# A change to a kernel

A Trainium2 kernel in Tile for eight cores. Each change is traced through the code before it is run; then its result is given, and at the end why.

## The inputs

From the reference program:

~~~python
D_MODEL = 1024
BATCH = 1
SEQ = 256
DEPTH = 2
MIX_A = 512
SGU_GROUPS = 4
SGU_DG = MIX_A // SGU_GROUPS
CHUNK = 128
N_Q_HEADS = 8
N_KV_HEADS = 2
HEAD_DIM = 64
GQ = N_Q_HEADS // N_KV_HEADS
MIX_B = N_Q_HEADS * HEAD_DIM
MIX_WIDTH = MIX_A + MIX_B
WINDOW = 128
BLOCK = 128
N_BUCKETS = 32
MAX_DISTANCE = 128
D_FF = 2816
IN_COLS = 2 * MIX_A + MIX_B + 2 * N_KV_HEADS * HEAD_DIM
EPS = 1e-6
NEG_INF = -1e30
kernel_name = "hybrid_sgu_swa_macaron_encoder"
_drawn_inputs = setup_float32
def setup_float32(seed: int = 0) -> dict:
    key = jax.random.key(0)
    ks = jax.random.split(key, 20)
    f = jnp.float32
    nrm = lambda k, shape, scale: jax.random.normal(k, shape, f) * scale
    gain = lambda k, shape: 1.0 + 0.05 * jax.random.normal(k, shape, f)
    return {
        "x": jax.random.normal(ks[0], (BATCH, SEQ, D_MODEL), f),
        "ffn1_norm": gain(ks[1], (DEPTH, D_MODEL)),
        "ffn1_w_in": nrm(ks[2], (DEPTH, D_MODEL, 2 * D_FF), D_MODEL ** -0.5),
        "ffn1_w_out": nrm(ks[3], (DEPTH, D_FF, D_MODEL), D_FF ** -0.5),
        "mix_norm": gain(ks[4], (DEPTH, D_MODEL)),
        "w_mix_in": nrm(ks[5], (DEPTH, D_MODEL, IN_COLS), D_MODEL ** -0.5),
        "sgu_norm": gain(ks[6], (DEPTH, MIX_A)),
        "sgu_w": nrm(ks[7], (DEPTH, SGU_GROUPS, CHUNK, CHUNK), 0.5 * CHUNK ** -0.5),
        "sgu_b": gain(ks[8], (DEPTH, SGU_GROUPS, CHUNK)),
        "q_norm": gain(ks[9], (DEPTH, HEAD_DIM)),
        "k_norm": gain(ks[10], (DEPTH, HEAD_DIM)),
        "sink": nrm(ks[11], (DEPTH, N_Q_HEADS), 0.5),
        "rel_bias": nrm(ks[12], (N_BUCKETS, N_Q_HEADS), 0.5),
        "w_mix_out": nrm(ks[13], (DEPTH, MIX_WIDTH, D_MODEL), MIX_WIDTH ** -0.5),
        "ffn2_norm": gain(ks[14], (DEPTH, D_MODEL)),
        "ffn2_w_in": nrm(ks[15], (DEPTH, D_MODEL, 2 * D_FF), D_MODEL ** -0.5),
        "ffn2_w_out": nrm(ks[16], (DEPTH, D_FF, D_MODEL), D_FF ** -0.5),
    }
def setup_float32(seed=0):
    import zlib
    import numpy as np
    out = dict(_drawn_inputs(seed))
    spreads = {}
    factors = {'sgu_norm': 3.929, 'q_norm': 8.0, 'k_norm': 8.0, 'sink': 8.0}
    for name, (base, spread) in spreads.items():
        noise = np.random.default_rng([zlib.crc32(name.encode()), seed]).standard_normal(out[name].shape)
        drawn = base * np.exp(spread * noise) if base else spread * noise
        out[name] = __import__('jax').numpy.asarray(drawn.astype(out[name].dtype))
    for name, factor in factors.items():
        out[name] = (out[name] * factor).astype(out[name].dtype)
    return out
def setup_inputs():
    return {k: jnp.asarray(v).astype(jnp.bfloat16) for k, v in setup_float32(0).items()}
~~~

## The kernel

This version passes the check below. Parts that the changes do not touch are left out, as marked.

~~~python
import math
import ml_dtypes
import numpy as np
from concourse import mybir
import concourse.bass as bass
BF = mybir.dt.bfloat16
HF = mybir.dt.float16
F32 = mybir.dt.float32
A = mybir.AluOpType
AF = mybir.ActivationFunctionType
AX = mybir.AxisListType
ET = mybir.EngineType
G8 = [list(range(8))]
ALL = ("core_a", "core_b", "hbm")
D = 1024
EPS = 1e-6
GC = math.sqrt(2.0 / math.pi)
EHI = float(ml_dtypes.bfloat16(EPS / D))
ELO = float(ml_dtypes.bfloat16(EPS / D - EHI))
# ... lines 20 to 26 stand in the diff
        "sgu_norm": (None, ALL),
        "sgu_w": (None, ("core_a", "core_b"), None, None),
        "sgu_b": (None, ("core_a", "core_b"), None),
        "sink": (None, ALL),
        "rel_bias": (None, ALL),
    }
def _bucket(rel):
# ... lines 34 to 48 left out
def kernel(tc, ins, outs):
    nc = tc.nc
    PE, V, S, P = nc.tensor, nc.vector, nc.scalar, nc.gpsimd
    x, out = ins["x"], outs[0]
    const_d = nc.inline_tensor(_consts(), name="k_consts")
    vskew = nc.dram_tensor("vskew", [128, 512], BF, kind="Internal")
    with (
        tc.sbuf_pool(name="wp", bufs=1) as wp,
        tc.sbuf_pool(name="rp", bufs=1) as rp,
        tc.sbuf_pool(name="sb", bufs=1) as sb,
        tc.sbuf_pool(name="sb2", bufs=2) as sb2,
# ... lines 60 to 72 stand in the diff
        idhalf = wp.tile([128, 128], HF, name="idhalf")
        identf = wp.tile([128, 128], F32, name="identf")
        ident2 = wp.tile([128, 128], F32, name="ident2")
        ones = wp.tile([128, 128], BF, name="ones")
        onesh = wp.tile([128, 64], HF, name="onesh")
        blk = wp.tile([128, 128], BF, name="blk")
        ehi = wp.tile([8, 128], BF, name="ehi")
        elo = wp.tile([8, 128], BF, name="elo")
        eps1 = wp.tile([128, 1], F32, name="eps1")
        eps2 = wp.tile([128, 1], F32, name="eps2")
        xa = [wp.tile([128, 1024], BF, name=f"xa{h}") for h in range(2)]
# ... lines 84 to 96 stand in the diff
        gqr = wp.tile([2, 64], BF, name="gqr")
        gkr = wp.tile([2, 64], BF, name="gkr")
        gqk2 = wp.tile([2, 2, 64], F32, name="gqk2")
        gqkc = wp.tile([128, 2], F32, name="gqkc")
        gs = wp.tile([128, 2, 64], BF, name="gs")
        snk = wp.tile([128, 2], BF, name="snk")
        relc = wp.tile([33, 1], BF, name="relc")
        bias = [[wp.tile([128, 258], BF, name=f"bias{l}{h}") for h in range(2)] for l in range(2)]
        vb16 = wp.tile([128, 512], BF, name="vb16")
        wz = vb16
        zz = [wp.tile([128, 256], HF, name=f"zz{h}") for h in range(2)]
        mk = wp.tile([1, 1], F32, name="mk")
        wq = []
        def pbank(shape, dt, name, tag):
            n = 2048 // (4 if dt == F32 else 2)
            t = ps.tile([128, n], dt, name=name, tag=tag)
            v = t[0 : shape[0], 0 : math.prod(shape[1:])]
            return v if len(shape) == 2 else v.rearrange("p (a b) -> p a b", b=shape[2])
        def dep(a, b):
            tc.add_manual_dep(a.ins, b.ins.name, mybir.DependencyInfo(mybir.DependencyClass.Sync, mybir.DependencyReason.DATA), reason="pace")
        def release(us, inst=None):
            while wq and us >= wq[0][0] - 0.05:
                c, fn = wq.pop(0)
                us -= c
                i = fn()
                if inst is not None:
                    dep(i, inst)
        def ld_in(f, l):
            w = ins[f"ffn{f}_w_in"][l, :, :]
            def one(t, o, c):
                return 1.08, lambda: nc.sync.dma_start(out=t[f, l][:, 4 * c : 4 * c + 4, :], in_=w[512 * c : 512 * c + 512, bass.ds(pid * 352 + o, 352)].rearrange("(r p) c -> p r c", p=128))
            wq.extend([one(wg, 0, 0), one(wg, 0, 1), one(wu, 2816, 0), one(wu, 2816, 1)])
# ... lines 129 to 134 stand in the diff
                    s = w[:, bass.ds(pid * 128, 128)].rearrange("(r q) d -> r q d", q=352)[:, 128 * k : 128 * k + n, :].rearrange("r p d -> p r d")
# ... lines 136 to 142 stand in the diff
            offs = [1024 + 64 * pid, 1536 + 64 * (pid // 4), 64 * pid, 512 + 64 * pid, 576 + 64 * pid - 128 * (pid % 2), 1664 + 64 * (pid // 4)]
            def one(i, o):
                return 0.73, lambda: nc.sync.dma_start(out=wm[l][:, :, 64 * i : 64 * i + 64], in_=w[:, bass.ds(o, 64)].rearrange("(r p) c -> p r c", p=128))
            wq.extend(one(i, o) for i, o in enumerate(offs))
            v = ins["w_mix_out"][l, :, :]
            for i in range(2):
                wq.append((0.73, lambda i=i: nc.sync.dma_start(out=wmo[l][:, i, :, :], in_=v[512 * i : 512 * i + 512, :].rearrange("(r p) d -> p r d", p=64))))
        with tc.manual_schedule(engines={ET.PE, ET.DVE, ET.Activation, ET.Pool, ET.SP}):
            ld_in(1, 0)
            ld_out(1, 0)
            ld_mix(0)
            for f, l in ((2, 0), (1, 1)):
                ld_in(f, l)
                ld_out(f, l)
            ld_mix(1)
            ld_in(2, 1)
            ld_out(2, 1)
            S.dma_start(out=xa[0][:], in_=x[0, 0:128, :])
            S.dma_start(out=grow[0:8, :], in_=ins["ffn1_norm"][0, :].rearrange("(s p) -> s p", p=128))
# ... lines 162 to 172 stand in the diff
            P.dma_start(out=relc[0:32, :], in_=ins["rel_bias"][:, :])
            P.dma_start(out=grow[9:11, :], in_=ins["mix_norm"][:, :])
            P.dma_start(out=grow[11:13, :], in_=ins["ffn2_norm"][:, :])
            P.dma_start(out=gqr[:], in_=ins["q_norm"][:, :])
            P.dma_start(out=gkr[:], in_=ins["k_norm"][:, :])
            V.memset(wz[:], 0.0)
# ... lines 179 to 192 left out
            P.tensor_scalar(out=ident2[:], in0=identf[:], scalar1=2.0, scalar2=None, op0=A.mult)
            V.tensor_scalar(out=idhalf[:], in0=identf[:], scalar1=0.5, scalar2=None, op0=A.mult)
            with tc.collective(replica_groups=G8, shared_outs=shared, sems=len(shared)) as cc:
                sem_i = [0]
                def xchg(dst, src, **kw):
                    s = cc.sems[sem_i[0]]
                    sem_i[0] += 1
                    inc = cc.remote_dma_broadcast_einops(dst, src, remote_sem=s, **kw)
                    cc.wait_inc(s, inc, acquire=[dst])
                def a2a(dst, src):
                    xchg(dst[:], src[:], rearrange="R p S f -> S p R f")
                def mark():
                    return P.memset(mk[:], 0.0)
                def ag(dst, src, pat="R p f -> S p R f"):
                    xchg(dst[:], src[:], repeat=pat)
                xin, rows, ss0 = [None, None], [None, None], [None, None]
                xold, xg = [None, None], [None, None]
                xin0 = [wp.tile([128, 8, 128], HF, name=f"xin0{h}") for h in range(2)]
                def init_half(h):
                    pts = [pbank([128, 4, 128], BF, name=f"pt{h}{c}", tag=(("o0", "o1"), ("t", "g"))[h][c]) for c in range(2)]
                    if h == 0:
                        pgc = pbank([128, 8], BF, name="pgc", tag="st")
                        PE.transpose(pgc[:], grow[0:8, :], ident[0:8, 0:8])
                        V.tensor_copy(gcol[:, 0:8], pgc[:])
                    for r in range(8):
                        PE.transpose(pts[r // 4][:, r % 4, :], xa[h][:, 128 * r : 128 * r + 128], ident[:])
                    sq = sb.tile([128, 1024], BF, name="sq0", tag="po0")
                    ss0[h] = sb.tile([128, 1], F32, name="ss0", tag=f"ss0{h}")
                    S.activation(sq[:], xa[h][:], AF.Square, accum_out=ss0[h][:])
                    if h:
                        for r in range(4, 8):
                            S.activation(xin0[h][:, r, :], pts[1][:, r - 4, :], AF.Copy, scale=gcol[:, r : r + 1])
                    for c in range(2 - h):
                        V.tensor_tensor(out=xin0[h][:, 4 * c : 4 * c + 4, :], in0=pts[c][:], in1=gcol[:, 4 * c : 4 * c + 4].unsqueeze(2).to_broadcast([128, 4, 128]), op=A.mult)
                    xin[h] = xin0[h]
                pend = [[], []]
                def warm(tag, n, c=512):
                    t = pbank([128, 512], F32, name="warm", tag=tag)
                    for _ in range(n):
                        PE.matmul(t[:, 0:c], ident[:], wz[:, 0:c], start=True, stop=True)
                NEXT = {9: 11, 11: 8, 8: 10, 10: 12}
                def flush(h, n=9):
                    for _ in range(n):
                        if pend[h]:
                            pend[h].pop(0)()
                def bc_mm(h, o):
                    if rows[h] is None:
                        PE.matmul(o, ss0[h][:].to_broadcast([128, 128]), identf[:], start=True, stop=True)
                    else:
                        PE.matmul(o, ones[0:8, :], rows[h][:], start=True, stop=True)
                def rstd1(src, name, scale, eps):
                    t = sb.tile([128, src.shape[-1]], F32, name="ln" + name, tag="ln" + name)
                    S.activation(t[:], src, AF.Ln, scale=scale, bias=eps[:])
                    return t
                def rstd2(o, t):
                    S.activation(o, t[:], AF.Exp, scale=-0.5)
                def rstd(o, src, name, scale, eps):
                    rstd2(o, rstd1(src, name, scale, eps))
                def ffn_norm(h):
                    pbc = pbank([128, 128], F32, name="pbc", tag="st")
                    bc_mm(h, pbc[:])
                    ibc = sb2.tile([128, 128], HF, name="ibc", tag=f"ibc{h}")
                    rstd(ibc[:], pbc[:], "bc", 1.0 / D, eps1)
# ... lines 256 to 282 stand in the diff
                            ibc = ffn_norm(h)
# ... lines 284 to 298 stand in the diff
                    uu = sb.tile([128, 3, 128], HF, name="uu", tag="uu")
                    hh = sb2.tile([128, 3, 128], HF, name="hh", tag="hh")
                    rn = (128, 128, 96)
                    pgs = (pg[:, 0, :], pg[:, 1, :], pg2[:])
                    pus = (pu[:, 0, :], pu1[:] if send else pu[:, 1, :], pu2[:])
                    def at(t, i):
                        return t[0 : rn[i], i, :]
                    def e(i):
                        S.activation(at(ee, i), at(gg, i), AF.Exp, scale=-1.0)
                    def n(i):
                        S.activation(at(ee, i), at(ee, i), AF.Ln, bias=1.0)
                    def g(i):
                        S.activation(at(sl, i), at(ee, i), AF.Exp, scale=-1.0)
                    def u(i):
                        V.tensor_tensor(out=at(uu, i), in0=pus[i], in1=ibc[0 : rn[i], :], op=A.mult)
                    def w(i):
                        V.tensor_tensor(out=at(sl, i), in0=at(sl, i), in1=at(gg, i), op=A.mult)
                    def o(i):
                        V.tensor_tensor(out=at(hh, i), in0=at(sl, i), in1=at(uu, i), op=A.mult)
                        if send:
                            send(i, at(hh, i))
                    for i in range(3):
                        V.tensor_tensor(out=at(gg, i), in0=pgs[i], in1=ibc[0 : rn[i], :], op=A.mult)
                    for fn, i in ((e, 0), (e, 1), (n, 0), (e, 2), (g, 0), (n, 1), (n, 2), (g, 1), (g, 2)):
                        fn(i)
                    for fn, i in ((w, 0), (u, 0), (u, 1), (o, 0), (w, 1), (mid, 3), (o, 1), (mid, 2), (u, 2), (w, 2), (o, 2)):
                        fn(i)
                    return hh
                def ffn_out(h, f, l, st, mid):
                    hh = hhs[h]
                    w = wo[f, l]
                    o0 = pbank([128, 4, 128], F32, name="o0", tag="o0")
                    o1 = pbank([128, 4, 128], F32, name="o1", tag="o1")
                    for k in range(3):
                        n = (128, 128, 96)[k]
                        for d in range(8):
                            o = (o0, o1)[d // 4]
                            PE.matmul(o[:, d % 4, :], w[0:n, k, 128 * d : 128 * d + 128], hh[0:n, k, :], start=(k == 0 and d % 4 == 0), stop=(k == 2 and d % 4 == 3))
                        if k == 1:
                            mid()
                    po = sb.tile([128, 8, 128], HF, name="po", tag=f"po{h}")
# ... lines 340 to 353 stand in the diff
                    return sq
                def stats(h, st, sq, gi):
                    xn = xold[h]
                    prow = pbank([1, 128], F32, name="prow", tag="st")
                    PE.matmul(prow[:], ones[:, 0:1], sq[:], start=True, stop=True)
                    row = sb.tile([1, 128], BF, name="row", tag=f"row{h}")
                    S.activation(row[:], prow[:], AF.Copy)
                    ag(rs[st][h], row, "R p f -> S (R p) f")
                    if h == 1 and st in (0, 1, 3, 4):
                        release(4.8 if st in (0, 3) else 3.8, mark())
                    if h == 0 and st in (1, 4):
                        release(1.1, mark())
                    if gi != 12:
                        ng = NEXT[gi]
                        xg[h] = sb2.tile([128, 128], F32, name="xgn", tag=f"xg{h}")
                        P.tensor_scalar(out=xg[h][:], in0=xn[:], scalar1=gcol[:, ng : ng + 1], scalar2=None, op0=A.mult)
                    xin[h], rows[h] = rg[st][h], rs[st][h]
                def reduce_to_next(h, st, gi):
                    box = []
                    def part1():
                        red = pbank([128, 128], F32, name="red", tag="red")
                        for s in range(8):
                            PE.matmul(red[:], idhalf[:], ra[st][h][:, s, :], start=(s == 0), stop=(s == 7))
                        box.append(red)
                    return [part1, lambda: finish_half(h, st, box[0], gi), lambda: box.append(next_x(h, box[0])), lambda: stats(h, st, box[1], gi)]
# ... lines 379 to 381 left out
                def do_ffn(f, l, st, gi, extra=()):
                    for h in range(2):
                        flush(h)
                        hhs[h] = ffn_in(h, f, l, lambda n: flush(1 - h, 1) if len(pend[1 - h]) == n else None)
                        if extra:
                            extra.pop(0)()
                        ffn_out(h, f, l, st, lambda: flush(1 - h))
# ... lines 389 to 397 stand in the diff
                        flush(h)
                        if bcs[h] is None:
                            bcs[h] = ffn_norm(h) if h else None
                        ffn_in(h, f, l, ibc=bcs[h], send=lambda i, t, h=h: xchg(rh[i][h][:], t, repeat="R p f -> S p R f"))
                        if h == 0:
                            bcs[1] = ffn_norm(1)
                        fin[h] = pbank([128, 128], F32, name="fin", tag=("o0", "o1")[h])
                        PE.matmul(fin[h][:], xold[h][:], ident2[:], start=True, stop=False)
                    for h in range(2):
                        red = fin[h]
                        for k in range(3):
                            for r in range(8):
                                PE.matmul(red[:], rh[k][h][:, r, :], w[0 : (128, 128, 96)[k], k, r, :], start=False, stop=(k == 2 and r == 7))
                        xs = sb.tile([128, 128], BF, name="xsf", tag=f"xsf{h}")
                        ev = V.tensor_scalar(out=xs[:], in0=red[:], scalar1=0.5, scalar2=None, op0=A.mult)
                        ag(rg[st][h], xs)
                    for h in range(2):
                        i = nc.sync.dma_start(out=out[0, 128 * h : 128 * h + 128, :], in_=rg[st][h][:].rearrange("p a b -> p (a b)"))
                        if h == 0:
                            dep(i, ev)
                def do_mix(l, st, gi):
                    pqk, pz, pzu, pss, sm, sqk, qkT, vbt, iv, ibc, pexp, den, psc, red = ([None] * 2 for _ in range(14))
                    tt, sg, yy, rv = ([None] * 2 for _ in range(4))
# ... lines 421 to 423 left out
                    def head_mm(h, i):
                        if i:
                            bc_mm(h, sm[h][:, 0:128])
                        else:
                            PE.matmul(sm[h][:, 128:129], rows[h][:], ones[0:8, 0:1], start=True, stop=True)
# ... lines 429 to 432 left out
                    def head_ex(h, i):
                        if i:
                            ibc[h] = sb.tile([128, 128], HF, name="ibcm", tag=f"ibc{h}")
# ... lines 436 to 439 left out
                    def pqk_mm(h):
                        pqk[h] = pbank([128, 128], F32, name="pqk", tag=("g", "u")[h])
                        pz[h] = pbank([128, 192], F32, name="pz", tag=("u2", "t")[h])
                        pzu[h] = pbank([64, 128], F32, name="pzu", tag=("t", "u2")[h])
                        sm[h] = pbank([128, 132], F32, name="sm", tag=("o0", "o1")[h])
                        pss[h] = pbank([128, 128], F32, name="pss", tag=("o1", "o0")[h])
                        for r in range(8):
                            PE.matmul(pqk[h][:, 0:128], wm[l][:, r, 0:128], xin[h][:, r, :], start=(r == 0), stop=(r == 7))
                        sqk[h] = sb.tile([128, 128], BF, name="sqk", tag=f"sqk{h}")
                        S.activation(sqk[h][:], pqk[h][:, 0:128], AF.Square)
                    def pss_mm(h, i):
                        q = pss[h]
                        if i:
                            PE.matmul(q[:], blk[:], sqk[h][:], start=False, stop=True)
                        else:
                            PE.matmul(q[:], ehi[:], rows[h][:], start=True, stop=False)
                            PE.matmul(q[:], elo[:], rows[h][:], start=False, stop=False)
                    def pz_mm(h, c):
                        for r in range(4 * c, 4 * c + 4):
                            PE.matmul(pz[h][:, 0:192], xin[h][:, r, :], wm[l][:, r, 192:384], start=(r == 0), stop=(r == 7))
# ... lines 460 to 500 left out
                    def ssv(h):
                        y = yy[h]
                        ssvs[h] = sb.tile([128, 1], F32, name="ssv", tag=f"ssv{h}")
                        junk = sb.tile([128, 128], BF, name="junk", tag="junk")
                        V.scalar_tensor_tensor(out=junk[:], in0=y[:, 0:128], scalar=1.0, in1=y[:, 0:128], op0=A.mult, op1=A.mult, accum_out=ssvs[h][:])
# ... lines 506 to 508 left out
                    def vn(h):
                        vns[h] = sb.tile([128, 64], HF, name="vn", tag=f"vn{h}")
                        V.scalar_tensor_tensor(out=vns[h][:], in0=yy[h][:, 0:64], scalar=rv[h][:], in1=gs[:, l, :], op0=A.mult, op1=A.mult)
                    psgs = [None] * 2
                    def gate_b(h):
                        psg = psgs[h] = pbank([64, 128], F32, name="psg", tag="st")
                        PE.matmul(psg[:], ones[0:1, 0:64], brow[:, l, :], start=True, stop=False)
                    def gate_w(h):
                        PE.matmul(psgs[h][:], vns[h][:], wsT[l][:], start=False, stop=True)
                    def gate2(h):
                        cs = sb.tile([64, 128], HF, name="cs", tag=f"cs{h}")
                        V.tensor_tensor(out=cs[:], in0=psgs[h][:], in1=yy[h][0:64, 128:256], op=A.mult)
                        ag(rcs[st][h], cs)
                    def att_b(h):
                        psc[h] = pbank([128, 257], F32, name="psc", tag=("red", "g")[h])
                        PE.matmul(psc[h][:], ident[:], bias[l][h][:, 0:257], start=True, stop=False)
                    def scores(h, bs):
                        for b in bs:
                            PE.matmul(psc[h][:, 128 * b : 128 * b + 128], qkT[h][:, 0, :], qkT[b][:, 1, :], start=False, stop=(b == 1))
                    def att_m(h):
                        nm = nms[h] = sb.tile([128, 1], F32, name="nm", tag=f"nm{h}")
                        V.tensor_reduce(out=nm[:], in_=psc[h][:], axis=AX.X, op=A.min)
                    def att_e(h):
                        nm = nms[h]
                        pexp[h] = sb.tile([128, 257], HF, name="pexp", tag=f"pexp{h}")
                        den[h] = sb.tile([128, 1], F32, name="den", tag=f"den{h}")
                        S.activation(pexp[h][:], psc[h][:], AF.Exp, bias=nm[:], scale=-1.0, accum_out=den[h][:])
                    rdens = [None, None]
                    rb, pdg, ppT, pT, pao = [None] * 2, [None] * 2, [None] * 2, [None] * 2, [None] * 2
                    def att_x(h):
                        ppT[h] = pbank([128, 2, 128], HF, name="ppT", tag=("t", "u")[h])
                        for b in range(2):
                            PE.transpose(ppT[h][:, b, :], pexp[h][:, 128 * b : 128 * b + 128], identh[:])
                    def att_t(h):
                        pT[h] = sb.tile([128, 2, 128], HF, name="pT", tag=f"pT{h}")
# ... lines 544 to 547 left out
                    def att_d(h):
                        rden = rdens[h]
                        pdg[h] = sb.tile([128, 128], HF, name="pdg", tag=f"pdg{h}")
                        V.tensor_scalar(out=pdg[h][:], in0=identh[:], scalar1=rden[:], scalar2=None, op0=A.mult)
                    def att_b2(h):
                        pr = pbank([64, 128], F32, name="pr", tag=("red", "g")[h])
                        PE.matmul(pr[:], onesh[:], pdg[h][:], start=True, stop=True)
                        rb[h] = sb.tile([64, 128], HF, name="rb", tag=f"rb{h}")
                        S.activation(rb[h][:], pr[:], AF.Copy)
                    def att_p(h):
                        pao[h] = pbank([64, 128], F32, name="pao", tag=("o0", "o1")[h])
                        for b in range(2):
                            PE.matmul(pao[h][:], vbt[b][:], pT[h][:, b, :], start=(b == 0), stop=(b == 1))
                    def att_o(h):
                        ca = sb.tile([64, 128], HF, name="ca", tag=f"ca{h}")
                        V.tensor_tensor(out=ca[:], in0=pao[h][:], in1=rb[h][:], op=A.mult)
                        ag(rca[st][h], ca)
                    def mout(h, i):
                        if red[h] is None:
                            red[h] = pbank([128, 128], F32, name="redm", tag=("red", "o1")[h])
                            first = True
                        else:
                            first = False
                        src = (rcs, rca)[i][st][h]
                        for r in range(8):
                            PE.matmul(red[h][:], wmo[l][:, i, r, :], src[:, r, :], start=(first and r == 0), stop=(not first and r == 7))
                    def tail(h):
                        box = []
                        return [lambda: finish_half(h, st, red[h], gi), lambda: box.append(next_x(h, red[h])), lambda: stats(h, st, box[0], gi)]
                    flush(0)
                    pqk_mm(0)
                    pz_mm(0, 0)
                    head_mm(0, 0)
                    head_ln(0, 0)
                    pss_mm(0, 0)
                    pss_mm(0, 1)
                    nrm(0)
                    head_mm(0, 1)
# ... lines 586 to 589 left out
                    flush(1, 3)
# ... lines 591 to 594 left out
                    flush(1)
# ... lines 596 to 603 left out
                    warm("st", 1)
# ... lines 605 to 609 left out
                    warm("st", 1)
# ... lines 611 to 635 left out
                    warm("o0", 1)
                    att_x(0)
                    warm("o0", 1)
# ... lines 639 to 648 left out
                    warm("o1", 3)
# ... lines 650 to 673 left out
                    pend[0] = tail(0)
                    flush(0, 2)
# ... lines 676 to 680 left out
                    flush(0)
                    warm("u2", 2)
                    pend[1] = [lambda: mout(1, 0)] + tail(1)
                    late.append(1)
                pset = []
                def setup_res():
                    for i in range(2):
                        V.scalar_tensor_tensor(out=gqk2[:, i, :], in0=gqr[:], scalar=-0.125, in1=gkr[:], op0=A.mult, op1=A.mult)
                    init_half(1)
                    pv = pbank([128, 512], F32, name="pv", tag="st")
                    PE.matmul(pv[:], relc[:].to_broadcast([33, 128]), cst[:], start=True, stop=True)
                    S.activation(vb16[:], pv[:], AF.Copy, scale=-1.0)
                    P.dma_start(out=vskew[:, :], in_=vb16[:])
                    def rest():
                        px = pbank([128, 528], BF, name="px", tag="red")
                        for h in range(2):
                            PE.transpose(px[:, 128 * h : 128 * h + 128], xo[h][:], ident[:])
                        PE.transpose(px[:, 512:525], grow[:], ident[0:13, 0:13])
                        for l in range(2):
                            PE.transpose(px[:, 256 + 128 * l : 384 + 128 * l], wsn[:, l, :], ident[:])
                        pq = pbank([128, 2], F32, name="pq", tag="u2")
                        PE.transpose(pq[:], gqk2[:].rearrange("l a b -> l (a b)"), identf[0:2, 0:2])
                        for h in range(2):
# ... lines 704 to 709 stand in the diff
                        for h in range(2):
                            xg[h] = sb2.tile([128, 128], F32, name=f"xg{h}", tag=f"xg{h}")
                            P.tensor_scalar(out=xg[h][:], in0=xold[h][:], scalar1=gcol[:, 9:10], scalar2=None, op0=A.mult)
                        for l in range(2):
                            for h in range(2):
                                P.tensor_scalar(out=bias[l][h][:, 256:257], in0=snk[:, l : l + 1], scalar1=-1.0, scalar2=None, op0=A.mult)
                        for h in range(2):
                            P.dma_start(out=bias[0][h][:, 0:256], in_=bass.AP(vskew, 255 - 128 * h, [[511, 128], [1, 256]]))
                    pset.append(rest)
                def setup_mix():
                    pset[0]()
                warm("red", 4)
                init_half(0)
# ... lines 723 to 735 stand in the diff
~~~

## The check

Each version is built for the chip and then run in the instruction-level simulator with its race detector on. The run must end, and the outputs must be finite and agree with the reference within bounds. A version can fail by a data race, a semaphore race, a deadlock, NaN or inf, wrong values, a read of memory that it has not written, or a refusal by the build. The simulator fills memory that was never written with NaN and refuses most reads of bytes that still belong to an earlier tile. Tile gives a tile its slot at its first write; tiles of one tag take their slots in the order in which the code first writes them, while other ready work may be reordered; a deadlock over slots is found when the kernel is built. The race detector takes semaphore waits and drains, with what follows from them, as order. Queue order serves between TensorE's matmuls and transposes, except in the row-tile case below; on another engine it does not order a compute instruction's write after an earlier compute instruction's read, whatever the distance. It also counts as data races, when nothing orders them, two engines on one PSUM bank and 32-partition quadrant, reads included; two matmuls from different row tiles of one tiling mode into one bank and quadrant; and two Pool instructions in which different Q7 cores both read or both write the same 16 partitions, the cores being counted from each operand's start partition. A wait on an engine's compute instruction covers its earlier compute instructions. Most reads of SBUF or PSUM bytes last written under another tensor's name are refused, padding included.

## Change 1, to the kernel above

~~~diff
--- before.py
+++ after.py
@@ -20,7 +20,7 @@
 FF = ((1, 0), (2, 0), (1, 1), (2, 1))
 def input_shard_spec():
     return {
-        "ffn1_w_out": (None, ALL, None),
+        "ffn1_w_out": (None, None, ALL),
         "w_mix_out": (None, None, ALL),
         "mix_norm": (None, ALL),
         "ffn2_norm": (None, ALL),
@@ -60,13 +60,14 @@
         tc.psum_pool(name="ps", bufs=1) as ps,
     ):
         pid = nc.sync.partition_id()
-        ra = {s: [rp.tile([128, 8, 128], HF, name=f"ra{s}{h}") for h in range(2)] for s in (0, 2, 3)}
+        ra = {s: [rp.tile([128, 8, 128], HF, name=f"ra{s}{h}") for h in range(2)] for s in (2,)}
         rcs = {s: [rp.tile([64, 8, 128], HF, name=f"rcs{s}{h}") for h in range(2)] for s in (1, 4)}
         rca = {s: [rp.tile([64, 8, 128], HF, name=f"rca{s}{h}") for h in range(2)] for s in (1, 4)}
-        rh = [[rp.tile([(128, 128, 96)[k], 8, 128], HF, name=f"rh{k}{h}") for h in range(2)] for k in range(3)]
+        rhs = {s: [[rp.tile([(128, 128, 96)[k], 8, 128], HF, name=f"rh{s}{k}{h}") for h in range(2)] for k in range(3)] for s in (0, 3, 5)}
+        rh = rhs[5]
         rg = [[rp.tile([128, 8, 128], HF if s < 5 else BF, name=f"rg{s}{h}") for h in range(2)] for s in range(6)]
         rs = [[rp.tile([8, 128], BF, name=f"rs{s}{h}") for h in range(2)] for s in range(5)]
-        shared = [t[:] for grp in (*ra.values(), *rcs.values(), *rca.values(), *rh, *rg, *rs) for t in grp]
+        shared = [t[:] for grp in (*ra.values(), *rcs.values(), *rca.values(), *rhs[0], *rhs[3], *rhs[5], *rg, *rs) for t in grp]
         cst = wp.tile([33, 512], BF, name="cst")
         ident = wp.tile([128, 128], BF, name="ident")
         identh = wp.tile([128, 128], HF, name="identh")
@@ -84,13 +85,14 @@
         xo = [wp.tile([128, 128], BF, name=f"xo{h}") for h in range(2)]
         grow = wp.tile([13, 128], BF, name="grow")
         gcol = wp.tile([128, 13], F32, name="gcol")
+        gcolh = wp.tile([128, 13], F32, name="gcolh")
         wg, wu, wo = {}, {}, {}
         for f, l in FF:
-            wg[f, l] = wp.tile([128, 8, 352], BF, name=f"wg{f}{l}")
-            wu[f, l] = wp.tile([128, 8, 352], BF, name=f"wu{f}{l}")
-            wo[f, l] = wp.tile([128, 3, 1024] if (f, l) != (2, 1) else [128, 3, 8, 128], BF, name=f"wo{f}{l}")
-        wm = [wp.tile([128, 8, 384], BF, name=f"wm{l}") for l in range(2)]
-        wmo = [wp.tile([64, 2, 8, 128], BF, name=f"wmo{l}") for l in range(2)]
+            wg[f, l] = wp.tile([128, 8, 352], BF, name=f"wg{f}{l}") if (f, l) != (2, 1) else wg[1, 0]
+            wu[f, l] = wp.tile([128, 8, 352], BF, name=f"wu{f}{l}") if (f, l) != (2, 1) else wu[1, 0]
+            wo[f, l] = wp.tile({(2, 0): [128, 3, 1024], (2, 1): [128, 3, 8, 128]}.get((f, l), [128, 8, 3, 128]), BF, name=f"wo{f}{l}")
+        wm = [wp.tile([128, 8, 384], BF, name="wm")] * 2
+        wmo = [wp.tile([64, 2, 8, 128], BF, name="wmo")] * 2
         wsn = wp.tile([128, 2, 128], BF, name="wsn")
         wsT = [wp.tile([128, 128], BF, name=f"wsT{l}") for l in range(2)]
         brow = wp.tile([1, 2, 128], BF, name="brow")
@@ -129,6 +131,15 @@
         def ld_out(f, l):
             w = ins[f"ffn{f}_w_out"][l, :, :]
             t = wo[f, l]
+            if f == 1:
+                s = w.rearrange("(r q) d -> r q d", q=352)
+                for c in range(2):
+                    v = s[4 * c : 4 * c + 4, 0:256, :].rearrange("r (p t) d -> p r t d", t=2)
+                    wq.append((0.79, lambda v=v, c=c: nc.sync.dma_start(out=t[:, 4 * c : 4 * c + 4, 0:2, :], in_=v)))
+                for c in range(2):
+                    v = s[4 * c : 4 * c + 4, 256:352, :].rearrange("r p d -> p r d")
+                    wq.append((0.55, lambda v=v, c=c: nc.sync.dma_start(out=t[0:96, 4 * c : 4 * c + 4, 2, :], in_=v)))
+                return
             for k in range(3):
                 n = (128, 128, 96)[k]
                 if (f, l) == (2, 1):
@@ -136,7 +147,7 @@
                     for c in range(2):
                         wq.append((0.73, lambda s=s, n=n, k=k, c=c: nc.sync.dma_start(out=t[0:n, k, 4 * c : 4 * c + 4, :], in_=s[:, 4 * c : 4 * c + 4, :])))
                 else:
-                    s = w[128 * k : 128 * k + n, :] if f == 1 else w[bass.ds(pid * 352 + 128 * k, n), :]
+                    s = w[bass.ds(pid * 352 + 128 * k, n), :]
                     wq.append((0.75, lambda s=s, n=n, k=k: nc.sync.dma_start(out=t[0:n, k, :], in_=s)))
         def ld_mix(l):
             w = ins["w_mix_in"][l, :, :]
@@ -162,11 +173,11 @@
             S.preload_act_table_set("natural_log_exp_and_others")
             release(4.4)
             nc.sync.dma_start(out=xa[1][:], in_=x[0, 128:256, :])
-            release(2.3)
             for h in range(2):
                 nc.sync.dma_start(out=xo[h][:], in_=x[0, 128 * h : 128 * h + 128, bass.ds(pid * 128, 128)])
             nc.sync.dma_start(out=grow[8:9, :], in_=ins["ffn1_norm"][1:2, bass.ds(pid * 128, 128)])
             nc.sync.dma_start(out=wsn[:], in_=ins["sgu_w"][:, 0, :, :].rearrange("l p q -> p l q"))
+            release(1.6)
             P.memset(identf[:], 0.0)
             P.affine_select(out=identf[:], in_=identf[:], compare_op=A.not_equal, fill=1.0, base=0, pattern=[[-1, 128]], channel_multiplier=1)
             P.dma_start(out=cst[:], in_=const_d[:, :])
@@ -256,27 +267,32 @@
                     return ibc
                 def ffn_in(h, f, l, mid=lambda n: None, ibc=None, send=None):
                     xi, g_w, u_w = xin[h], wg[f, l], wu[f, l]
-                    cols = [(0, 128), (128, 256), (256, 352)]
                     pg = pbank([128, 2, 128], F32, name="pg", tag="g")
                     pg2 = pbank([96, 128], F32, name="pg2", tag="t")
                     pu = pbank([128, 2, 128], F32, name="pu", tag="u")
                     pu1 = pbank([128, 128], F32, name="pu1", tag="red") if send else None
                     pu2 = pbank([96, 128], F32, name="pu2", tag="u2")
-                    def mm(o, w, c):
+                    def lhs(w, r, k):
+                        if k == 2:
+                            return w[:, r, 256:352]
+                        if f == 1:
+                            return w[:, r, 0:256].rearrange("p (a t) -> p a t", t=2)[:, :, k]
+                        return w[:, r, 128 * k : 128 * k + 128]
+                    def mm(o, w, k):
                         for r in range(8):
-                            PE.matmul(o, w[:, r, c[0] : c[1]], xi[:, r, :], start=(r == 0), stop=(r == 7))
+                            PE.matmul(o, lhs(w, r, k), xi[:, r, :], start=(r == 0), stop=(r == 7))
                     if not started:
                         started.append(1)
-                        for w, o2, o1 in ((g_w, pg, pg2), (u_w, pu, pu2)):
+                        for w, os in ((g_w, (pg[:, 0, :], pg[:, 1, :], pg2[:])), (u_w, (pu[:, 0, :], pu1[:], pu2[:]))):
+                            same = w is g_w
                             for c in range(2):
                                 for k in range(3):
                                     for r in range(4 * c, 4 * c + 4):
-                                        o = o2[:, k, :] if k < 2 else o1[:]
-                                        PE.matmul(o, w[:, r, cols[k][0] : cols[k][1]], xi[:, r, :], start=(r == 0 and k != 1), stop=(r == 7 and k != 0))
+                                        PE.matmul(os[k], lhs(w, r, k), xi[:, r, :], start=(r == 0 and not (same and k == 1)), stop=(r == 7 and not (same and k == 0)))
                                 if ibc is None:
                                     ibc = ffn_norm(h)
                     else:
-                        mm(pg[:, 0, :], g_w, cols[0])
+                        mm(pg[:, 0, :], g_w, 0)
                         if late:
                             flush(1 - h, 1)
                         if ibc is None:
@@ -284,15 +300,15 @@
                         if late:
                             late.pop()
                             flush(1 - h, 2)
-                        mm(pg[:, 1, :], g_w, cols[1])
-                        mm(pg2[:], g_w, cols[2])
+                        mm(pg[:, 1, :], g_w, 1)
+                        mm(pg2[:], g_w, 2)
                         if len(pend[1 - h]) == 1:
                             flush(1 - h)
-                        mm(pu[:, 0, :], u_w, cols[0])
-                        mm(pu1[:] if send else pu[:, 1, :], u_w, cols[1])
+                        mm(pu[:, 0, :], u_w, 0)
+                        mm(pu1[:] if send else pu[:, 1, :], u_w, 1)
                         if len(pend[1 - h]) == 4:
                             flush(1 - h, 1)
-                        mm(pu2[:], u_w, cols[2])
+                        mm(pu2[:], u_w, 2)
                     gg = sb2.tile([128, 3, 128], HF, name="gg", tag="gg")
                     ee = sb.tile([128, 3, 128], F32, name="ee", tag="ee")
                     sl = sb2.tile([128, 3, 128], HF, name="sl", tag="sl")
@@ -340,14 +356,17 @@
                     V.tensor_copy(po[:, 0:4, :], o0[:])
                     S.activation(po[:, 4:8, :], o1[:], AF.Copy)
                     a2a(ra[st][h], po)
-                    release(2.0 if h and st in (0, 3) else 3.3, mark())
-                def finish_half(h, st, red, gi):
+                    release(2.9, mark())
+                def finish_half(h, st, red, gi, half=False):
                     xs = sb.tile([128, 128], HF, name="xs", tag=f"xs{h}")
-                    V.scalar_tensor_tensor(out=xs[:], in0=red[:], scalar=gcol[:, gi : gi + 1], in1=xg[h][:], op0=A.mult, op1=A.add)
+                    V.scalar_tensor_tensor(out=xs[:], in0=red[:], scalar=(gcolh if half else gcol)[:, gi : gi + 1], in1=xg[h][:], op0=A.mult, op1=A.add)
                     ag(rg[st][h], xs)
-                def next_x(h, red):
+                def next_x(h, red, half=False):
                     xn = sb2.tile([128, 128], F32, name="xn", tag=f"xold{h}")
-                    V.tensor_tensor(out=xn[:], in0=red[:], in1=xold[h][:], op=A.add)
+                    if half:
+                        V.scalar_tensor_tensor(out=xn[:], in0=red[:], scalar=0.5, in1=xold[h][:], op0=A.mult, op1=A.add)
+                    else:
+                        V.tensor_tensor(out=xn[:], in0=red[:], in1=xold[h][:], op=A.add)
                     sq = sb.tile([128, 128], BF, name="sq", tag=f"sq{h}")
                     S.activation(sq[:], xn[:], AF.Square)
                     xold[h] = xn
@@ -389,9 +408,43 @@
                         if extra:
                             extra.pop(0)()
                         pend[h] = reduce_to_next(h, st, gi)
+                def do_ffn_ag(f, l, st, gi, extra=(), pace=()):
+                    w = wo[f, l]
+                    rr = rhs[st]
+                    extra, pace = list(extra), list(pace)
+                    for h in range(2):
+                        flush(h)
+                        ffn_in(
+                            h,
+                            f,
+                            l,
+                            lambda n: flush(1 - h, 1) if len(pend[1 - h]) == n else None,
+                            send=lambda i, t: xchg(rr[i][h][:], t, repeat="R p f -> S p R f"),
+                        )
+                        if h == 0 and pace:
+                            release(pace.pop(0), mark())
+                        if extra:
+                            extra.pop(0)()
+                    for h in range(2):
+                        red = pbank([128, 128], F32, name="redf", tag=("o0", "o1")[h])
+                        for k in range(3):
+                            n = (128, 128, 96)[k]
+                            for r in range(8):
+                                PE.matmul(red[:], w[0:n, r, k, :], rr[k][h][:, r, :], start=(k == 0 and r == 0), stop=(k == 2 and r == 7))
+                            if h == 1 and k == 0:
+                                stats(0, st, sq0, gi)
+                                if pace:
+                                    release(pace.pop(0), mark())
+                        finish_half(h, st, red, gi, True)
+                        if h == 0:
+                            sq0 = next_x(h, red, True)
+                        else:
+                            sq1 = next_x(h, red, True)
+                            pend[1] = [lambda: stats(1, st, sq1, gi)]
                 def do_last():
                     f, l, st = 2, 1, 5
                     w = wo[f, l]
+                    release(99, mark())
                     fin = [None, None]
                     bcs = [None, None]
                     for h in range(2):
@@ -704,6 +757,7 @@
                             xold[h] = sb2.tile([128, 128], F32, name=f"xold{h}", tag=f"xold{h}")
                             V.tensor_copy(xold[h][:], px[:, 128 * h : 128 * h + 128])
                         V.tensor_copy(gcol[:, 8:13], px[:, 520:525])
+                        V.tensor_scalar(out=gcolh[:, 8:13], in0=px[:, 520:525], scalar1=0.5, scalar2=None, op0=A.mult)
                         V.tensor_copy(gqkc[:], pq[:])
                         for l in range(2):
                             V.tensor_copy(wsT[l][:], px[:, 256 + 128 * l : 384 + 128 * l])
@@ -723,13 +777,12 @@
                 P.dma_start(out=brow[:], in_=ins["sgu_b"][:, 0, :].unsqueeze(0))
                 P.dma_start(out=snk[:], in_=ins["sink"].rearrange("l o -> o l").partition_broadcast(128).rearrange("p o l -> p (o l)"))
                 warm("red", 1)
-                release(2.25)
                 nc.sync.dma_start(out=gs[:], in_=ins["sgu_norm"][:, :].partition_broadcast(128))
-                do_ffn(1, 0, 0, 9, extra=[setup_res, setup_mix])
+                do_ffn_ag(1, 0, 0, 9, extra=[setup_res, setup_mix], pace=[1.9, 0.75])
                 do_mix(0, 1, 11)
                 for h in range(2):
                     P.tensor_copy(bias[1][h][:, 0:256], bias[0][h][:, 0:256])
                 do_ffn(2, 0, 2, 8)
-                do_ffn(1, 1, 3, 10)
+                do_ffn_ag(1, 1, 3, 10, pace=[1.1, 0.75])
                 do_mix(1, 4, 12)
                 do_last()
~~~

### Trace

1. The diff in order.
   - (a) `ffn1_w_out` is sharded on its last axis, so the local slice is [2, 2816, 128].
   - (b) `ra` keeps only stage 2; `rhs` holds 18 gather tiles for stages 0, 3 and 5; `shared` lists them.
   - (c) `gcolh` is new; `wg`/`wu` of (2,1) alias (1,0); `wm` and `wmo` become one tile each; `wo` for f==1 is [128, 8, 3, 128].
   - (d) `ld_out` for f==1 queues four pieces costing 0.79, 0.79, 0.55, 0.55.
   - (e) `release(2.3)` becomes a later `release(1.6)`.
   - (f) `ffn_in` picks interleaved columns through `lhs`; the first pass uses bank `red` for `pu1`.
   - (g) `ffn_out` releases 2.9; `finish_half` and `next_x` gain `half`.
   - (h) `do_ffn_ag` is new, and `do_last` begins with `release(99, mark())`.
   - (i) `gcolh` is written in `rest`.
   - (j) `release(2.25)` is removed; the two FFN1 calls use `do_ffn_ag` with `pace`.

2. Hidden-index pairing. For f==1 and k<2, `lhs` takes columns 2p+k. `ld_out` reads rows `"r (p t) d -> p r t d"`, so `t[p, r, k, :]` is row 352r + 2p + k. For k=2 both sides use 256 to 351. Core r's activations land in `rr[k][h][:, r, :]` by `"R p f -> S p R f"`. Contracted partitions are 128, 128 and 96 on both sides. The products pair.

3. Half scaling. The old path multiplied by `idhalf`; the new one has `red` unscaled. `finish_half(..., True)` uses `gcolh[:, gi]`, with gi = 9 and 10. `gcolh[:, 8:13]` is written in `rest`, run by `setup_mix` as the second `extra`, before the output loop. `next_x` uses scalar 0.5. Both operands are PSUM with SBUF, which VectorE may take. Closed.

4. First-pass accumulation. `same` is true for `g_w`: k=0 starts bank `g`, k=1 does not start, and k=1 carries the stop. For `u_w`, each of `pu[:, 0, :]`, `pu1`, `pu2` sits in its own bank and starts at r=0. The Trainium skill's PSUM page says that a start clears a whole bank in the written quadrants, and no two starts share a bank here. `send` is always given on that first call, so `pu1` is not None.

5. Space. Per partition, `ra` loses 4 tiles of 2 KiB, `rhs` gains 12 of 2 KiB (+16 KiB net); the aliases save 11 KiB (`wg`, `wu`), 6 KiB (`wm`) and 4 KiB (`wmo`). Use falls by about 5 KiB.

6. Aliased weights: are loads traced after the earlier readers? This needs the queue run by hand. `release` pops while `us >= wq[0][0] - 0.05`, and does not carry a remainder. The queue: 4×1.08 for (1,0); 0.79, 0.79, 0.55, 0.55; 8×0.73 for `ld_mix(0)`; 4×1.08 for (2,0); 3×0.75; and so on.
   - `release(4.4)`: four pops, 0.08 left.
   - `release(1.6)`: two 0.79 pops, 0.02 left.
   - `release(2.25)`: gone.
   - `pace` 1.9, after `ffn_in` of h=0: 0.55, 0.55, then 0.80 ≥ 0.68, so mix item 0; 0.07 left.
   - `pace` 0.75, at h==1, k==0: mix item 1; 0.02 left.

   `wo[1, 0]` is therefore complete before its matmuls. `stats(0, 0, ...)` releases nothing, since its h==0 branch asks for st in (1, 4). No load overtakes a reader of an aliased tile; the danger is the opposite one.

7. What does `do_mix(0, 1, 11)` find in `wm`? Item i fills columns 64i to 64i+63. Two items mean that columns 0:128 are written and 128:384 are not. The other six wait for `stats(1, 0, ...)`, where `release(4.8, ...)` pops six. That call sits in `pend[1] = [lambda: stats(1, st, sq1, gi)]`.

8. When does `pend[1]` run? `do_mix` begins:
   - `flush(0)`: `do_ffn_ag` puts nothing in `pend[0]`, so it does nothing.
   - `pqk_mm(0)`: reads `wm[l][:, r, 0:128]`, written.
   - `pz_mm(0, 0)`: `PE.matmul(pz[h][:, 0:192], xin[h][:, r, :], wm[l][:, r, 192:384], ...)` for r = 0 to 3. This reads items 3, 4 and 5.
   - `flush(1, 3)` stands later, after `head_mm(0, 1)`.

   So the loads for columns 192:384 are traced after the matmul that reads them. They become later writes for which the matmul does not wait; the matmul reads bytes that nothing wrote.

9. Could something else have written them? Both `wm` entries are one tile, and only `ld_mix` writes it. In the old version the count was different: 2.3 took `ld_out`, 2.25 took three mix items, `ffn_out` took 3.3 and 2.0, so all eight were loaded before `do_mix`. Lines 179 to 192, 379 to 381 and 421 to 423 are left out; no printed line there releases, and the old budget works without one.

10. Later phases lag too. `stats(0, 1)` releases 1.1, one piece of `wg[2, 0]`; `mm(pg[:, 0, :], g_w, 0)` then reads r = 0 to 7, while chunk r = 4 to 7 comes with `stats(1, 1)`, flushed after it. In `ffn_out(0, 2, 0, 2, ...)` the release that would bring `wo[2, 0]` follows the matmuls that read it. Left-out lines of `do_mix` might release more, but they cannot help step 8's read unless they stand before it.

11. Other new accesses. The interleaved stationary operand steps 2 elements along the free dimension with dim 0 as the partition, a legal pattern. `fin` and `redf` use tags `o0` and `o1` after earlier readers are traced. `stats(0)` inside h==1 uses `sq0`, set at h==0. These raise no fault.

12. Weighing. Index pairing, scaling, banks and space hold. The pacing does not: with `release(2.25)` and the `ffn_out` releases removed, only two of eight mix pieces are issued before `pz_mm(0, 0)`. That is trace order, so it holds on every schedule. The first fault expected is a read of never-written bytes in `wm` columns 192:384; NaN would follow from it if the read itself were not refused. The remaining doubt is a release in unseen lines.

Verdict before the run: it reads memory that it has not written, or goes out of bounds (chance of passing: 8 in 100).

### Result

The version read memory that it had not written, or went out of bounds.

~~~text
concourse.bass_interp.WorkerFailure: Worker process crashed during simulation: 1 (exit code 1), 3 (exit code 1), 5 (exit code 1), 8 (exit code 1)
Worker 1 raised RuntimeError: Attempt to read data for sbuf tensor wm_191 (id: 86) accessed memory that's uninitialized
(The other workers' errors are in this exception's `raised`, and on stderr.)
~~~

## Trying a fix

Steps 6 to 8 found it: `wm_191` is the one `wm` tile, and `pace=[1.9, 0.75]` issues two of eight mix pieces before `pz_mm(0, 0)`. `pace=[1.1, 0.75]` repeats the slip, leaving stale layer-0 columns. Each `pace` must finish its mix load before `do_mix`.

~~~diff
--- before.py
+++ after.py
@@ -779,10 +779,10 @@
                 warm("red", 1)
                 nc.sync.dma_start(out=gs[:], in_=ins["sgu_norm"][:, :].partition_broadcast(128))
-                do_ffn_ag(1, 0, 0, 9, extra=[setup_res, setup_mix], pace=[1.9, 0.75])
+                do_ffn_ag(1, 0, 0, 9, extra=[setup_res, setup_mix], pace=[4.8, 2.2])
                 do_mix(0, 1, 11)
                 for h in range(2):
                     P.tensor_copy(bias[1][h][:, 0:256], bias[0][h][:, 0:256])
                 do_ffn(2, 0, 2, 8)
-                do_ffn_ag(1, 1, 3, 10, pace=[1.1, 0.75])
+                do_ffn_ag(1, 1, 3, 10, pace=[3.7, 2.2])
                 do_mix(1, 4, 12)
                 do_last()
~~~

The first pair pops two 0.55 pieces, then five and three mix pieces. `stats(1, 0)` then loads all of `wg[2, 0]` and `wu[2, 0]`, and `wo[2, 0]` follows before its readers. The second pair completes `ld_mix(1)`, whose loads stay behind the layer-0 readers. No tile or semaphore is added. The remaining risk is a race or value fault in the gather path that the crash hid; it weighs moderately. Chance of passing: 80 in 100.

The patched version passed the check.

The run confirms that the enlarged `pace` budgets cure the uninitialised read and that the rest of the gather path passes; the patched version was not run on a chip. The second `pace` edit was not tested alone. "Must" is too strong: flushing `stats(1, ...)` before `do_mix` would also bring the first mix load in time, though step 10's lag in `wg[2, 0]` and `wo[2, 0]` would remain. Given up is the later spacing of the mix loads. `ffn_in` and `do_mix` still lack a check that their weights are issued.

## Why change 1 failed

The rule, from the code and the message: a load traced after its reader cannot supply it, and `release` pops by a time budget without asking what the next reader needs. Before the change, budgets of 2.25, 3.3 and 2.0 issued all eight mix pieces in time. A chip would compute wrong values too, since the program itself multiplies by bytes not yet loaded.

The trace in hindsight. The forecast was right. Step 8 decided it, from the counts of steps 6 and 7. The recount agrees: 4.4 leaves 0.08, 1.6 leaves 0.02, 1.9 leaves 0.07, 0.75 leaves 0.02, and space falls by about 5 KiB.

Steps 9 and 10 relied in part on left-out lines, which both said. The result settles that no hidden release saved the first mix. Step 10's later lag in `wg[2, 0]` and `wo[2, 0]` was not reached in the failing run. In the patched version `stats(1, 0)` has 4.8 for the four `ld_in(2, 0)` pieces, and `wo[2, 0]` follows through `stats(0, 1)` and `stats(1, 1)`, before `ffn_out` reads it.

To carry over. When a change removes or moves calls that pop a budgeted load queue, replay the budget by hand and check that each weight slice is issued in the code before the first matmul that reads it, including pops hidden in deferred closures.
